# A change to a kernel

A Trainium2 kernel in Tile. Each change is traced through the code before it is run; then its result is given, and at the end why.

## The inputs

From the reference program:

~~~python
D_MODEL = 1024
BATCH = 1
SEQ = 256
DEPTH = 2
GRID_W = 64
CTX_LEN = 256
CHUNK = 128
GM_HEADS = 4
GM_HD = 64
GM_W = GM_HEADS * GM_HD
ATT_HEADS = 8
KV_HEADS = 2
HEAD_DIM = 64
Q_PER_KV = ATT_HEADS // KV_HEADS
ATT_W = ATT_HEADS * HEAD_DIM
KV_W = KV_HEADS * HEAD_DIM
WINDOW = 128
ROPE_BASE = 10000.0
SSM_HEADS = 4
SSM_HD = 64
SSM_W = SSM_HEADS * SSM_HD
SSM_GROUPS = 2
SSM_STATE = 128
BC_W = SSM_GROUPS * SSM_STATE
CONV_K = 5
XBC_W = SSM_W + 2 * BC_W
MIX_W = GM_W + ATT_W + SSM_W
IN_SIZES = (GM_W, GM_W, ATT_W, KV_W, KV_W, SSM_W, XBC_W, 2 * SSM_HEADS)
IN_W = 2 * GM_W + ATT_W + 2 * KV_W + SSM_W + XBC_W + 2 * SSM_HEADS
D_FF = 2816
N_EXPERTS = 8
TOP_K = 2
N_DENSE = (DEPTH + 1) // 2
N_MOE = DEPTH // 2
EPS = 1e-6
kernel_name = "hybrid_parallel_mixer_dit_trunk"
~~~

The reference program's inputs, by name, type and shape:

~~~text
x: float32 [1, 256, 1024]
c: float32 [1, 1024]
ctx: float32 [1, 256, 1024]
c_ctx: float32 [1024]
w_mod: float32 [2, 1024, 6144]
b_mod: float32 [2, 6144]
norm1_g: float32 [2, 1024]
norm2_g: float32 [2, 1024]
w_in: float32 [2, 1024, 2312]
w_out: float32 [2, 1024, 1024]
gm_v_g: float32 [2, 256]
gm_ws: float32 [2, 4, 128, 128]
gm_bs: float32 [2, 4, 128]
att_q_g: float32 [2, 64]
att_k_g: float32 [2, 64]
att_sink: float32 [2, 8]
ssm_conv_w: float32 [2, 5, 768]
ssm_conv_b: float32 [2, 768]
ssm_dt_bias: float32 [2, 2, 4]
ssm_a_log: float32 [2, 2, 4]
ssm_d: float32 [2, 4]
ssm_norm_g: float32 [2, 256]
ffn_w_gate: float32 [1, 1024, 2816]
ffn_w_up: float32 [1, 1024, 2816]
ffn_w_down: float32 [1, 2816, 1024]
moe_router: float32 [1, 1024, 8]
moe_w_gate: float32 [1, 8, 1024, 2816]
moe_w_up: float32 [1, 8, 1024, 2816]
moe_w_down: float32 [1, 8, 2816, 1024]
~~~

## The kernel

This version passes the check below. Parts that the changes do not touch are left out, as marked.

~~~python
import contextlib
from contextlib import ExitStack
import numpy as np
import concourse.bass as bass
import concourse.tile as tile
from concourse import mybir
F32 = mybir.dt.float32
F32R = mybir.dt.float32r
I32 = mybir.dt.int32
U32 = mybir.dt.uint32
AF = mybir.ActivationFunctionType
ALU = mybir.AluOpType
AX = mybir.AxisListType.X
PSUM = bass.MemoryType.PSUM
P = 128
D = 1024
KB = D // P
# ... lines 18 to 21 left out
NE = 8
# ... lines 23 to 25 left out
EPS = 1e-6
# ... lines 27 to 38 left out
NPARAM = 0
for _n, _w in (("b_mod", 2 * 48), ("g1", 2 * KB), ("g2", 2 * KB), ("conv_w", 2 * 6 * CONV_K), ("conv_b", 2 * 6),
               ("qg", 2), ("kg", 2), ("ssm_d", 2 * 2), ("ssm_g", 2 * 2), ("dt_bias", 2 * 8), ("a_log", 2 * 8),
               ("sink", 2 * 8)):
# ... lines 43 to 72 left out
    row, col = (t // 64).astype(f32), (t % 64).astype(f32)
# ... lines 74 to 83 left out
def pack(inp):
# ... lines 85 to 93 left out
    cT = np.zeros((P, KB, 38), f32)
    cT[:, :, 6] = a["c_ctx"].reshape(KB, P).T
    cT[:, :, 7] = a["c"][0].reshape(KB, P).T
    o["cT"] = cT
    o["consts"] = shape_constants()
    par = np.zeros((P, NPARAM), f32)
    def put(name, v):
        s, w = PARAMS[name]
        par[:, s:s + w] = v.reshape(P, w)
# ... lines 103 to 111 left out
    for n, src in (("dt_bias", "ssm_dt_bias"), ("a_log", "ssm_a_log"), ("sink", "att_sink")):
        put(n, np.broadcast_to(a[src].reshape(1, 16), (P, 16)))
    o["params"] = par
# ... lines 115 to 135 left out
    for j, n in enumerate(("moe_w_gate", "moe_w_up")):
        gu[:, :, :, :, :, j] = a[n][0].reshape(NE, 2, 4, P, NCH, 256).transpose(0, 4, 1, 3, 2, 5)
    mo[:, :, 2] = a["moe_w_down"][0].reshape(NE, NCH, 2, P, D).transpose(0, 1, 3, 2, 4).reshape(NE, NCH, P, 2048)
# ... lines 139 to 174 left out
def until(cond):
    while not cond():
        yield 0.5
class Weights:
# ... lines 179 to 184 left out
        self.raw, self.hl, self.at = {}, {}, {}
        self.land, self.ready = {}, {}
        self.queue = self.splits = 0.0
    def _load(self):
# ... lines 189 to 191 left out
        if isinstance(src, tuple):
            _, p, c, j = src
            src = net.d["moe"][0, c, j] if p == NE - 1 else net.d["moe"][bass.ds(net.expert(p), 1), c, j].rearrange("e p f -> p (e f)")
        pool, bufs = self.ring[self.at_ring]
        self.at_ring = (self.at_ring + 1) % len(self.ring)
        t = pool.tile([P, WW if pool is net.wp else 2048], F32, tag="raw", name="wraw", bufs=bufs)
        net.nc.sync.dma_start(t[:, :width], src)
        self.raw[i] = t
        self.at[i] = net.o.clk
# ... lines 201 to 207 left out
    def _split(self, halves=2):
# ... lines 209 to 216 left out
        if not self.half:
            n = self.nsplit % self.nhi
            self.nsplit += 1
            pool, bufs = (net.wp, 2) if n < 2 else (net.mp, self.nhi - 2)
            ww = WW if pool is net.wp else 2048
# ... lines 222 to 227 left out
        for h in range(self.half, min(n, self.half + halves)):
            cs = slice(width // n * h, width // n * (h + 1))
            nc.scalar.activation(hi[:, cs], t[:, cs], AF.Copy)
            nc.vector.tensor_tensor(lo[:, cs], t[:, cs], hi[:, cs].bitcast(F32), op=ALU.subtract)
# ... lines 232 to 261 left out
    def get(self, key):
        i = self.i_get
        assert self.items[i][0] == key, (self.items[i][0], key)
        self.i_get += 1
        self.advance(i)
        assert self.i_split > i, key
        if self.net.routed:
            self.net.o.clk = max(self.net.o.clk, self.ready[i] if self.items[i][3] else self.land[i])
        return self.hl[i] if self.items[i][3] else self.raw[i]
# ... lines 271 to 285 left out
class Net:
# ... lines 287 to 291 left out
    def dump(self, name, ap, src=slice(None)):
        if name in self.dbg:
            self.nc.sync.dma_start(self.dbg[name][:, src] if src != slice(None) else self.dbg[name], ap)
# ... lines 295 to 298 left out
    def bank(self, name="ps"):
        return self.pp.tile([P, 512], F32, tag="c", name=name, bufs=self.nc_banks)
# ... lines 301 to 304 left out
    def mm(self, out, l, r, start, stop):
        n = 1
        for x in r.shape[1:]:
            n *= x
        f = 1 if (l.dtype == F32R and n >= 256) else 4
        self.o.clk += f * max(n, 64) * 0.000422 + 0.002
        self.nc.tensor.matmul(out, l, r, start=start, stop=stop)
# ... lines 312 to 315 left out
    def c(self, name, a=0, b=None):
        o, w = CONSTS[name]
        t, o = (self.const, o) if o < NKEEP else (self.consta, o - NKEEP)
        return t[:, o + a:o + (w if b is None else b)]
    def par(self, name, a=0, b=None):
        o, w = PARAMS[name]
        return self.params[:, o + a:o + (w if b is None else b)]
    def col(self, name, i):
        o, _ = PARAMS[name]
        return self.params[:, o + i:o + i + 1]
    def rsqrt(self, ps, scale, n):
        nc = self.nc
        v, l, e = self.G(name="rs_v"), self.G(name="rs_l"), self.G(name="rs_e")
        nc.scalar.activation(v[:, :n], ps, AF.Identity, bias=self.eps, scale=scale)
        self.act_fn(l[:, :n], v[:, :n], AF.Ln)
        self.act_fn(e[:, :n], l[:, :n], AF.Exp, scale=-0.5)
# ... lines 332 to 335 left out
    def rsqrt_narrow(self, s, scale, n):
        nc = self.nc
        v, t, e = self.small([P, n], "nv"), self.small([P, n], "nl"), self.small([P, n], "ne")
        nc.vector.tensor_scalar(v, s, scale, EPS, op0=ALU.mult, op1=ALU.add)
        self.act_fn(t, v, AF.Ln)
        self.act_fn(e, t, AF.Exp, scale=-0.5)
# ... lines 342 to 345 left out
    def act_fn(self, out, in_, func, **kw):
        if func in (AF.Ln, AF.Exp):
            if self.table != "lnexp":
                self.load_table()
            self.table = "lnexp"
        else:
            self.table = func
        self.last_act = self.nc.scalar.activation(out, in_, func, **kw)
    def load_table(self):
        ins = getattr(self.last_act, "ins", self.last_act)
        if ins is None:
# ... lines 357 to 363 left out
    def mods(self, l, ns):
        ps = self.bulk("modp")
        for i, n in enumerate(ns):
# ... lines 367 to 369 left out
            halves = [self.w.get(("mod", l, n, h)) for h in range(2)]
            for h in range(2):
                for g in range(4):
                    self.mm(ps[32 * g:32 * g + 32, :], self.csil[:, 2 * g + h, 6 - 2 * i:38 - 2 * i],
# ... lines 374 to 378 left out
        rows = self.G(name="modrows")
        self.nc.scalar.activation(rows, ps, AF.Copy)
        self.o.spawn(self.mods_end(l, ns, rows), 1)
        yield
    def mods_end(self, l, ns, rows):
        nc = self.nc
        yield 0.8
        pt = self.bank("modt")
        for j in range(4):
            self.tp(pt[:, P * j:P * j + P], rows[:, P * j:P * j + P])
        m = self.modT[l]
        src = pt.rearrange("p (b g m) -> p b m g", b=4, g=4)
        for i, n in enumerate(ns):
            nc.vector.tensor_reduce(m[:, 4 * n:4 * n + 4, :], src[:, :, 2 * i:2 * i + 2, :], axis=AX, op=ALU.add)
        a, b = 4 * ns[0], 4 * ns[-1] + 4
        nc.vector.tensor_tensor(m[:, a:b, :], m[:, a:b, :],
                                self.par("b_mod", 48 * l + a, 48 * l + b).unsqueeze(2).to_broadcast([P, b - a, 2]), op=ALU.add)
        self.mods_done |= {(l, n) for n in ns}
    def norm(self, l, which, xready, halves=False):
# ... lines 398 to 406 left out
        last = KB - 2 if halves else KB
        for k in range(last):
            yield from until(lambda: all((k, s) in xready for s in range(2)))
# ... lines 410 to 419 left out
        m = self.modT[l]
        sc = None
# ... lines 422 to 426 left out
        def apply(ks, s, r):
            cs = slice(256 * s, 256 * s + 256)
            for k in ks:
                u = self.G(name="nu")
                nc.vector.scalar_tensor_tensor(u[:, cs], self.xT[k][:, cs], sc[:, k, s:s + 1], r, op0=ALU.mult, op1=ALU.mult)
                sh = m[:, a + k, s:s + 1]
                hi, lo = his[k][:, cs], los[k][:, cs]
                nc.scalar.activation(hi, u[:, cs], AF.Identity, bias=sh)
                if k % 2:
                    nc.scalar.activation(u[:, cs], u[:, cs], AF.Identity, bias=sh)
                    nc.gpsimd.tensor_tensor(lo, u[:, cs], hi.bitcast(F32), op=ALU.subtract)
                else:
                    nc.vector.scalar_tensor_tensor(lo, u[:, cs], sh, hi.bitcast(F32), op0=ALU.add, op1=ALU.subtract)
        if halves:
            for s in (1, 0):
                yield from until(lambda: all((k, s) in xready for k in (KB - 2, KB - 1)))
                c0 = 256 * s
                sq = sums(KB - 1, c0, c0 + 256)
                if s == 1:
# ... lines 446 to 448 left out
                    r1 = self.rsqrt(ps[:, c0:c0 + 256], 1.0 / D, 256)[:, :256]
                    if mods_in():
                        sc = self.scales(l, which)
            if sc is None:
                yield from until(mods_in)
                sc = self.scales(l, which)
# ... lines 455 to 458 left out
            r0 = self.rsqrt(ps[:, :256], 1.0 / D, 256)[:, :256]
# ... lines 460 to 464 left out
        r = self.rsqrt(ps, 1.0 / D, T)
        yield from until(mods_in)
        sc = self.scales(l, which)
# ... lines 468 to 472 left out
    def scales(self, l, which):
        sc = self.small([P, KB, 2], "sc")
        gain = self.par("g1" if which == 0 else "g2", KB * l, KB * l + KB)
        self.nc.vector.scalar_tensor_tensor(sc, self.modT[l][:, 24 * which + 8:24 * which + 16, :], 1.0,
                                            gain.unsqueeze(2).to_broadcast([P, KB, 2]), op0=ALU.add, op1=ALU.mult)
        return sc
# ... lines 479 to 492 left out
    def pair(self, l, ch, names, act, t0s):
        w = self.w.get(("win", l, ch))
        ps = [self.bulk(n) for n in names]
        if l == 1 and t0s == (0, 0) and self.fresh:
            self.fresh = False
            for a, b in ((CTX, T), (0, CTX)):
                yield from self.project([(ps[j][:, a:b], w, self.blockcol(j), a, b - a) for j in range(2)], act)
        else:
            yield from self.project([(ps[j][:, :T - t0s[j]], w, self.blockcol(j), t0s[j], T - t0s[j]) for j in range(2)], act)
        self.w.done()
        self.ps = ps
    def mixer_fg(self, l):
# ... lines 505 to 508 left out
        self.gvg = self.ka.tile([P, 256], F32, tag="gvg", name="gvg")
        self.gws = self.ka.tile([P, 4, P], F32, tag="gws", name="gws")
        self.gbs = self.ka.tile([P, 2, P], F32, tag="gbs", name="gbs")
        if l == 0:
            nc.sync.dma_start(self.const[:, 2 * P:], self.d["consts"][:, 2 * P:NKEEP])
            self.consta = self.ka.tile([P, NCONST - NKEEP], F32, name="consta")
            nc.sync.dma_start(self.consta, self.d["consts"][:, NKEEP:])
# ... lines 516 to 518 left out
        o.wait(lambda: self.act is not None)
# ... lines 520 to 530 left out
        for i, it in enumerate(order):
            if it == "m":
                ms.append(n)
                n += 1
                if len(ms) == 4 or order[i + 1:i + 2] != ["m"]:
                    yield from self.mods(l, ms)
                    ms = []
            else:
                yield from getattr(self, "fg_" + it.rstrip("0123"))(l, act, y0, *map(int, it[len(it.rstrip("0123")):]))
    def fg_kv(self, l, act, y0):
        yield from self.pair(l, 4, ("kp", "vp"), act, (0, 0))
# ... lines 542 to 546 left out
    def fg_q(self, l, act, y0, c):
        yield from self.pair(l, 2 + c, ("qp", "qp"), act, (y0, y0))
# ... lines 549 to 555 left out
    def fg_g(self, l, act, y0):
        nc = self.nc
        w = self.w.get(("wgd", l))
        dtp = self.small([P, TB, 8], "dtraw")
        for tp in range(2):
            g = self.G(name="gv") if tp >= y0 // CTX else None
            for i in range(2):
                t = 2 * tp + i
                ps = self.bulk("gvp")
                yield from self.gmlp_v(act, w, t, ps)
                nc.vector.tensor_copy(dtp[:, t, :], ps[:, 256:GD])
                if g is not None:
# ... lines 568 to 571 left out
    def fg_z(self, l, act, y0):
        yield from self.pair(l, 5, ("zp", "zp"), act, (y0, y0))
        self.sz = self.evac("z", y0)
    def fg_x(self, l, act, y0, c):
        c0 = CTX if (c == 2 and l == 1) else 0
        yield from self.pair(l, 6 + c, ("xbcp", "xbcp"), act, (c0, c0))
        for j in range(2):
            self.conv(2 * c + j, self.ps[j], c0)
        if all(t is not None for t in self.xbc):
# ... lines 581 to 583 left out
    def fg_u(self, l, act, y0):
        yield from self.pair(l, 0, ("gup", "gup"), act, (y0, y0))
# ... lines 586 to 594 left out
    def silus(self):
        yield 5.0
        sz = self.sz
        for t, c0 in zip(self.xbc, (0, 0, 0, 0, self.y0, self.y0)):
            self.act_fn(t[:, c0:], t[:, c0:], AF.Silu)
        self.late = True
        if sz is None:
            yield from until(lambda: self.sz is not None)
            yield 1.0
            sz = self.sz
        for z in sz:
            self.act_fn(z[:, self.y0:], z[:, self.y0:], AF.Silu)
        self.zdone = True
    def attentions(self, bs):
        for b in bs:
            yield from self.attention(b)
    def outproj(self, l):
# ... lines 612 to 615 left out
        def split():
            for i in order:
                yield from until(lambda: self.mix[i] is not None)
# ... lines 619 to 621 left out
                self.dump(f"mix{l}_{i}", self.mix[i][:, y0:], slice(y0, T))
# ... lines 623 to 627 left out
    def outproj_fg(self, l, his, los, order, lat_only):
        o, y0 = self.o, self.y0
        o.wait(lambda: len(his) == 8)
        if lat_only:
            self.kax.close()
            self.mk = self.pools.enter_context(self.tc.tile_pool(name="mk", bufs=1, side="right", reuse_waits="tile"))
# ... lines 634 to 636 left out
        for ch in range(4):
            w = self.w.get(("wout", l, ch))
            ps = [self.bulk("op") for _ in range(2)]
            cuts = ((CTX, T), (0, CTX)) if ch == 3 and not lat_only else ((y0, T),)
            for a, b in cuts:
                yield from self.project([(ps[j][:, a - y0:b - y0], w, self.blockcol(j, order), a, b - a) for j in range(2)], (his, los))
# ... lines 643 to 645 left out
    def residual(self, l, which, k, ps, y0, streams=(0, 1)):
        nc = self.nc
        for s in streams[y0 // CTX:]:
            xs = self.xT[k][:, 256 * s:256 * s + 256]
            nc.vector.scalar_tensor_tensor(xs, ps[:, 256 * s - y0:256 * s - y0 + 256], self.modT[l][:, 8 * which + k, s:s + 1], xs,
                                           op0=ALU.mult, op1=ALU.add)
            self.xready.add((k, s))
    def conv(self, blk, ps, c0):
# ... lines 654 to 659 left out
        acc = self.G(name="convacc")
        av = acc.rearrange("p (s t) -> p s t", t=256)[:, s0:, :]
        o = (l * 6 + blk) * CONV_K
        mid = CONV_K // 2
        nc.scalar.activation(acc[:, c0:], ps[:, :T - c0], AF.Identity, bias=self.col("conv_b", l * 6 + blk), scale=self.col("conv_w", o + mid))
        for t in (0, 1, 3, 4):
            nc.vector.scalar_tensor_tensor(av, xp[:, s0:, t:t + 256], self.col("conv_w", o + t), av, op0=ALU.mult, op1=ALU.add)
        self.xbc[blk] = acc
    def head_norm(self, ps, n, gcol):
# ... lines 669 to 674 left out
        pm = self.bank("hms")
# ... lines 676 to 680 left out
    def rope(self, dst):
        nc = self.nc
        pr = self.bank("rot")
# ... lines 684 to 698 left out
    def make_k(self, ps):
# ... lines 700 to 707 left out
        pw = self.bank("ksw")
        self.mm(pw, self.c("swap"), t, True, True)
        kd = [self.G(name=f"kd{i}") for i in range(2)]
        for kv in range(2):
            a, b = slice(64 * kv, 64 * kv + 64), slice(64 - 64 * kv, P - 64 * kv)
# ... lines 713 to 716 left out
    def make_v(self, vraw):
        yield 1.0
        pv = self.bank("vt")
# ... lines 720 to 725 left out
    def attention(self, b):
        nc, l, y0 = self.nc, self.l, self.y0
        kv = b // 2
        yield from until(lambda: self.k is not None and self.v is not None and self.q[b] is not None)
        qT, kd, vtok = self.q[b], self.k[kv], self.v
        out = self.G(name="att")
        hs = slice(8 * l + 2 * b, 8 * l + 2 * b + 2)
        def scores(s, qb):
# ... lines 734 to 737 left out
            for h in range(2):
                ps = self.pp.tile([P, 512], F32, tag="n", name="S", bufs=1) if h == self.SN else self.bank("S")
# ... lines 740 to 745 left out
            nm = self.small([P, 2], "nm", bufs=4)
            nc.vector.scalar_tensor_tensor(nm, mx, -0.125, self.nsink[:, hs], op0=ALU.mult, op1=ALU.min)
# ... lines 748 to 750 left out
            for h in range(2):
                p = self.G(name="prob")
                self.act_fn(p[:, :nk], S[h][:, :nk], AF.Exp, bias=nm[:, h:h + 1], scale=0.125, accum_out=sm[:, h:h + 1])
                pr.append(p)
            nc.vector.tensor_tensor(es, nm, self.nsink[:, hs], op=ALU.subtract)
            self.act_fn(es, es, AF.Exp)
# ... lines 757 to 761 left out
        def turned(s, qb, pr, PT):
            nk = 256 if s == 0 else 512
            for h in range(2):
                pt = self.bank("PTp")
# ... lines 766 to 770 left out
        def values(s, PT):
            po = self.bank("pv")
# ... lines 773 to 794 left out
    def gmlp_v(self, act, w, t, ps):
        whi, wlo = w
        his, los = act
        ts = slice(P * t, P * t + P)
        for k in range(KB):
            ws = slice(GD * k, GD * k + GD)
# ... lines 801 to 816 left out
    def gmlp_s(self):
        nc, y0 = self.nc, self.y0
        yield from until(lambda: self.late and self.zdone and all(t is not None for t in self.vh[y0 // CTX:]))
        gus, vh = self.gus, self.vh
        yield 1.0
        for t in vh[y0 // CTX:]:
            self.act_fn(t, t, AF.Gelu_apprx_tanh)
        for t in gus:
            self.act_fn(t[:, y0:], t[:, y0:], AF.Gelu_apprx_tanh)
        for t in range(y0 // CTX, 2):
            yield from self.gmlp_norm(vh[t])
        yield 4.0
        nt = (T - y0) // P
        for b in range(2):
            gu = gus[b]
            ps = self.bank("gs")
# ... lines 833 to 843 left out
    def ssd_dt(self, dtp):
        nc, l = self.nc, self.l
        x = self.small([P, TB, 8], "dtx")
        nc.vector.tensor_tensor(x, dtp, self.par("dt_bias", 8 * l, 8 * l + 8).unsqueeze(1).to_broadcast([P, TB, 8]), op=ALU.add)
        z = self.small([P, TB, 8], "dtz")
        nc.scalar.activation(z, x, AF.Abs)
        self.act_fn(z, z, AF.Exp, scale=-1.0)
# ... lines 851 to 864 left out
        nc.vector.tensor_tensor(da, dt, self.acoef[:, 8 * l:8 * l + 8].unsqueeze(1).to_broadcast([P, TB, 8]), op=ALU.mult)
        yield 6.5
        ps = self.bank("acp")
# ... lines 868 to 875 left out
        self.act_fn(eal, tot, AF.Exp)
        w = self.small([P, TB, 8], "wend", bufs=1)
        nc.vector.tensor_tensor(w, tot, ac, op=ALU.subtract)
        self.act_fn(w, w, AF.Exp)
# ... lines 880 to 882 left out
    def ssd(self):
        nc, l, y0 = self.nc, self.l, self.y0
        xbc = self.xbc
        yield from until(lambda: self.dtv is not None and self.late)
# ... lines 887 to 889 left out
        for lst, src in ((xt, 0), (bt, 2)):
            for pair in range(2):
                pt = self.bank("tok")
# ... lines 893 to 901 left out
        def scaled(src, coef, tb, d, name):
            o = self.ka.tile([P, 256], F32, tag=name, name=name, bufs=3)
# ... lines 904 to 908 left out
        for i in range(4):
# ... lines 910 to 914 left out
            xw = [scaled(xt, w, tbs[d], d, "xw") for d in range(2)]
            yield 2.0
            for d in range(2):
                tb = tbs[d]
                ps = self.bank("st")
                for g in range(2):
                    self.mm(ps[:, P * g:P * g + P], tok(bt, tb)[:, P * g:P * g + P], xw[d][:, P * g:P * g + P], True, True)
                S = self.ka.tile([P, 256], F32, tag="S", name="S", bufs=7)
                if prev[d] is None:
# ... lines 924 to 930 left out
        for tb in range(y0 // P, TB):
            ts = slice(P * tb, P * tb + P)
            yield 0.1
            pg = self.bank("Gp")
# ... lines 935 to 937 left out
            for d in range(2):
                tri = self.c("tri_b" if d else "tri_f")
                pa = self.bank("acB")
                for h in range(4):
                    self.mm(pa[:, P * h:P * h + P], da[:, tb, 4 * d + h:4 * d + h + 1].to_broadcast([P, P]), tri, True, True)
                gm = self.ka.tile([P, 2, P], F32, tag="gmask", name="gmask", bufs=2)
# ... lines 944 to 948 left out
                self.act_fn(seg, seg, AF.Exp)
# ... lines 950 to 955 left out
                if S is not None:
                    ce = self.G(name="ce")
                    self.act_fn(ce, pa, AF.Exp)
# ... lines 959 to 963 left out
            py = self.bank("y")
            for b in range(2):
                for i, (a, m) in enumerate(terms):
# ... lines 967 to 974 left out
    def ssd_gate(self):
        nc, l, y0 = self.nc, self.l, self.y0
        n = T - y0
        yield from until(lambda: self.ysb is not None and self.zdone)
# ... lines 979 to 986 left out
        ps = self.bank("gss")
# ... lines 988 to 995 left out
    def ffn_up(self, fs, act, mids, cuts=((0, T),)):
        ws, ps = [], []
        for f in fs:
            ws.append(self.w.get(("fgu", f)))
            ps.append((self.bulk("fg"), self.bulk("fu")))
        for a, b in cuts:
            last = b == cuts[-1][1]
            groups = [[i] for i in range(len(fs))] if last else [list(range(len(fs)))]
            for grp in groups:
                yield from self.project([(ps[i][j][:, a:b], ws[i], lambda t, k, j=j: t[:, D * j + P * k:D * j + P * k + P], a, b - a)
                                         for i in grp for j in range(2)], act)
                if last:
                    self.w.done()
                    self.ffn_mid(*ps[grp[0]], mids)
    def ffn_mid(self, pg, pu, mids):
        s = self.G(name="fsil")
        self.act_fn(s, pg, AF.Silu)
# ... lines 1013 to 1016 left out
    def ffn_down(self, l, g, mids, nf):
        his, los = [m[0] for m in mids[:nf]], [m[1] for m in mids[:nf]]
        del mids[:nf]
        for ch in range(4):
            w = self.w.get(("fdn", g, ch))
            ps = [self.bulk("fd") for _ in range(2)]
            cuts = ((CTX, T), (0, CTX)) if ch == 3 and g == 2 else ((0, T),)
            for a, b in cuts:
                yield from self.project([(ps[j][:, a:b], w, self.blockcol(j), a, b - a) for j in range(2)], (his, los))
# ... lines 1026 to 1047 left out
    def plan(self):
# ... lines 1049 to 1080 left out
        for g, fs in enumerate((range(9), range(9, 17), range(17, 22))):
# ... lines 1082 to 1092 left out
        for kind, p, c in self.steps():
            for i in (range(2) if kind == "gu" else (2,)):
                key = (kind, p, c, i) if kind == "gu" else (kind, p, c)
                it.append((key, ("moe", p, c, i), 2048, self.wide(p) + (p == 0)))
        return it
    def phase_a(self):
        o = self.o
        o.fg(self.mods(0, [0, 1, 2, 3]))
        for l in range(2):
# ... lines 1102 to 1113 left out
            o.wait(lambda: self.act is not None)
            act, mids = self.act, []
            seq, n1 = self.mods_seq()
            for g, (fs, nf) in enumerate(((range(9), 8), (range(9, 17), 8), (range(17, 22), 6))):
# ... lines 1118 to 1136 left out
    def latent_norm(self, l, xready):
        nc = self.nc
        ps = self.pp.tile([P, 512], F32, tag="n", name="ssq", bufs=1)
        yield from until(lambda: all((l, j) in self.mods_done for j in range(6, 10)))
        sc, shift = self.scales(l, 1), self.modT[l][:, 24:32, :]
        self.hs = [(sc[:, k, 1:2], shift[:, k, 1:2]) for k in range(KB)]
        rt = [self.bank("rt") for _ in range(2)]
# ... lines 1144 to 1147 left out
        nc.vector.tensor_tensor(self.wr, self.wr, sc[:, :, 1:2].to_broadcast([P, KB, NE]), op=ALU.mult)
        for k in range(KB):
            yield from until(lambda: (k, 1) in xready)
# ... lines 1151 to 1156 left out
        r = self.rsqrt(ps[:, :LAT], 1.0 / D, LAT)
# ... lines 1158 to 1164 left out
        yield from until(lambda: self.accset)
        self.hr = [self.mk.tile([P, D], F32, name=f"hr{t}") for t in range(2)]
        for t in range(2):
            nc.scalar.activation(self.hr[t], self.acc[:, t, :], AF.Copy, scale=rc[:, t:t + 1])
        self.logits = L
    def route(self):
# ... lines 1171 to 1182 left out
        self.act_fn(dv, dv, AF.Exp)
# ... lines 1184 to 1191 left out
        for i, o in enumerate((o1, o2)):
# ... lines 1193 to 1198 left out
        pc = self.bank("pos")
        both = self.mask.rearrange("p t e -> p (t e)")
# ... lines 1201 to 1212 left out
        nc.vector.scalar_tensor_tensor(key, cnt, float(NE), i8, op0=ALU.mult, op1=ALU.subtract)
# ... lines 1214 to 1233 left out
        self.gate = places(self.gatee, "gate")
        nc.vector.tensor_copy(self.gate[:, :, NE:NE + 1], self.gate[:, :, 0:1])
# ... lines 1236 to 1250 left out
    def prelude(self, l):
        nc = self.nc
        self.accset = False
        self.mod5row = self.mk.tile([P, D], F32, name="mod5row")
        self.acc = self.mk.tile([P, 2, D], F32, name="acc")
        for q in range(2):
            yield from until(lambda: (l, 10 + q) in self.mods_done)
            pt = self.bank("m5")
            for j in range(4):
                self.mm(pt[:, P * j:P * j + P], self.modT[l][:, 40 + 4 * q + j, 1:2].to_broadcast([P, P]), self.c("ident"), True, True)
            nc.scalar.activation(self.mod5row[:, 512 * q:512 * q + 512], pt, AF.Copy)
        for q in range(2):
            yield from until(lambda: all((4 * q + j, 1) in self.xready for j in range(4)))
            yield 1.5
            for t in range(2):
                pt = self.bank("xT")
                for j in range(4):
                    self.tp(pt[:, P * j:P * j + P], self.xT[4 * q + j][:, CTX + P * t:CTX + P * t + P])
                nc.scalar.activation(self.acc[:, t, 512 * q:512 * q + 512], pt, AF.Copy)
        self.accset = True
    def expert(self, p):
        if p not in self.ex_reg:
            self.ex_reg[p] = self.nc.values_load(self.regs[:, p:p + 1], engines=[mybir.EngineType.SP], min_val=0, max_val=NE - 1)
        return self.ex_reg[p]
    def gather(self, g):
        nc = self.nc
        places = self.GROUPS[g]
        m = len(places)
        wide = self.wide(places[0])
        assert len({self.slots(p) for p in places}) == 1
        ns = self.slots(places[0])
        oh = [self.mp.tile([P, 192], F32, tag="oh", name="oh", bufs=2) for _ in range(2)]
        for i, p in enumerate(places):
            for t in range(2):
                nc.vector.tensor_scalar(oh[t][:, ns * i:ns * i + ns], self.c("iota", 0, ns),
                                        self.pos0[:, t, 0:1] if p == NE - 1 else self.pos[:, t, p:p + 1], None, op0=ALU.is_equal)
        yield 1.5
        if wide:
            x = self.mp.tile([P, 2, KB, P], F32R, tag="xw", name="xw", bufs=2)
        else:
            x = self.mp.tile([P, m, KB, self.slots(places[0])], F32, name=f"xs{g}", bufs=1)
        n = m * self.slots(places[0])
        nk = min(KB, 512 // n if n != 192 else 2)
        for k in range(0, KB, nk):
            ps = self.bank("xe")
            for j in range(nk):
                for t in range(2):
                    self.mm(ps[:, n * j:n * j + n], self.hr[t][:, P * (k + j):P * (k + j) + P], oh[t][:, :n], t == 0, t == 1)
            src = ps[:, :n * nk].rearrange("p (j i s) -> p i j s", j=nk, i=m)
            h = self.mp.tile([P, nk, P], F32, tag="xsum", name="h", bufs=self.YB) if wide else None
            for j in range(nk):
                sc, sh = self.hs[k + j]
                nc.scalar.activation(h[:, j, :] if wide else x[:, :, k + j, :], src[:, 0, j, :] if wide else src[:, :, j, :], AF.Identity,
                                     scale=sc, bias=sh)
            if wide:
                self.split(x[:, 0, k:k + nk, :], x[:, 1, k:k + nk, :], h)
            yield 1.0
        for i, p in enumerate(places):
# ... lines 1309 to 1315 stand in the diff
        for t in range(2):
            nc.vector.tensor_scalar(oh[:, t, :].rearrange("p (a b) -> p a b", b=n), self.c("iota", 0, n).unsqueeze(1).to_broadcast([P, P // n, n]),
                                    self.pos0[:, t, 0:1] if p == NE - 1 else self.pos[:, t, p:p + 1], None, op0=ALU.is_equal)
        yield 1.5
# ... lines 1320 to 1331 stand in the diff
    CAPS = (160, 128, 128, 64, 64, 64, 32, 32)
    GROUPS = ((7,), (1,), (3, 4, 5), (0,), (6, NE), (2,))
    AHEAD = {(7, 2): 1, (7, 3): 2, (1, 6): 3, (1, 8): 4, (0, 6): 5}
    RUNS = ((None, (4, 0)), (1, (6, 11)), (0, (6, 11)), (2, (4, 11)), (None, (2, 0)))
    SMALL = ((7, 6), (3, 4, 5))
    def rounds(self):
        small = [[(p, c) for p in ps for c in range(NCH)] for ps in self.SMALL]
        out = []
        for p, counts in self.RUNS:
            n = NCH if p is not None else max(counts)
            for i in range(n):
                ns = [q.pop(0) for q, m in zip(small, counts) for _ in range(m * (i + 1) // n - m * i // n)]
                out.append(((p, i) if p is not None else None, ns))
        assert not any(small)
        return out
    def steps(self):
        pw, pn, out = None, [], []
        for w, ns in self.rounds() + [(None, [])]:
            out += [("gu", *w)] if w else []
            out += [("dn", *pw)] if pw else []
            for m in (32, 64):
                out += [("gu", *x) for x in ns if self.slots(x[0]) == m] + [("dn", *x) for x in pn if self.slots(x[0]) == m]
            pw, pn = w, ns
        return out
    def slots(self, p):
        return 32 if p == NE else min(self.CAPS[p], P)
    def wide(self, p):
        return self.slots(p) == P
    def tiled(self, ps, x, w, ws, a, z):
        m = x.shape[-1]
        n = (ws.stop - ws.start) * m // P
        for g in range(P // m):
            self.mm(ps[m * g:m * g + m, :n], x, w[:, ws.start + n * g:ws.start + n * g + n], a, z)
            if g:
                self.o.clk -= 4 * n * 0.000422
    def tiled_up(self, ps, x, w, k):
        for g in range(2):
            r = 64 * (k % 2) + 32 * g
            ws = 512 * (k % 4) + 256 * g
            self.mm(ps[r:r + 32, :256], x[:, k, :], w[:, ws:ws + 256], k < 2, k >= KB - 2)
            if g or k % 2:
                self.o.clk -= 4 * 256 * 0.000422
    def narrow_mid(self, ps, m):
        v = self.mp.tile([P, 256], F32, tag=f"mid{m}", name="mid", bufs=2 if m == 32 else 1)
        self.nc.scalar.activation(v, ps[:, :256], AF.Copy)
        return v
    def turn(self, pt, at, v, m):
        for j in range(2):
            b = v[:, P * j:P * j + P]
            if m == 32:
                self.mm(pt[:, at + 64 * j:at + 64 * j + 64], b, self.sel, True, True)
            else:
                self.tp(pt[:, at + P * j:at + P * j + P], b)
    def turned(self, pt, at, m):
        src = pt[:, at:at + 4 * m].rearrange("p (j g s) -> p j g s", j=2, g=2)
        s = self.mp.tile([P, 2, m], F32, tag=f"silx{m}", name="silx", bufs=5 if m == 32 else 4)
        self.act_fn(s, src[:, :, 0, :], AF.Silu)
        self.nc.vector.tensor_tensor(s, s, src[:, :, 1, :], op=ALU.mult)
        return s
# ... lines 1391 to 1398 stand in the diff
        pw, pn = None, []
        for w, ns in self.rounds() + [(None, [])]:
            for x in ([w] if w else []) + ns:
                o.wait(lambda: x[0] in self.xe)
                if x in self.AHEAD:
                    o.spawn(self.gather(self.AHEAD[x]), 2)
            held, late = [], 0
            if w:
                p, c = w
                x = self.xe[p]
                if p == 0:
                    o.wait(lambda: NE in self.xe)
                ps = self.pp.tile([P, 512], F32, tag="gu", name="gu", bufs=2)
                for i in range(2):
                    t = self.w.get(("gu", p, c, i))
                    for kk in range(4):
                        k = 4 * i + kk
                        for j, (u, v) in enumerate(((x[0], t[0]), (x[1], t[0]), (x[0], t[1]))):
                            self.mm(ps, u[:, k, :], v[:, 512 * kk:512 * kk + 512], k == 0 and j == 0, k == KB - 1 and j == 2)
                    if p == 0:
                        held.append(t[2])
                        late += 1
                        self.w.hi_done()
                    else:
                        self.w.done()
                    yield
                sil = self.mp.tile([P, 256], F32, tag="sil", name="sil", bufs=1)
                self.act_fn(sil, ps[:, :256], AF.Silu)
                nc.vector.tensor_tensor(sil, sil, ps[:, 256:], op=ALU.mult)
            if pw:
                t = self.down(*pw[:4])
                if late or pw[0] == 0:
                    late += 1
                    self.w.hi_done()
                else:
                    self.w.done()
                yield
# ... lines 1436 to 1448 left out
            for m in (32, 64):
                for p, c in ns:
# ... lines 1451 to 1454 left out
                    for i in range(2):
                        t = self.w.get(("gu", p, c, i))
                        for k in range(4 * i, 4 * i + 4):
                            if m == 32:
                                self.tiled_up(ps, x, t, k)
                            else:
                                self.tiled(ps, x[:, k, :], t, slice(512 * (k % 4), 512 * (k % 4) + 512), k == 0, k == KB - 1)
# ... lines 1462 to 1469 left out
            if sx is not None:
                mids.insert(0, (NE, w[1], 32, sx))
            if mids:
                pt, at = self.bank("mTx"), 0
# ... lines 1474 to 1477 left out
            if w:
                pm = self.bank("mT")
                for j in range(2):
                    self.tp(pm[:, P * j:P * j + P], sil[:, P * j:P * j + P])
                mh = self.mp.tile([P, 256], F32R, tag="mh", name="mh", bufs=1)
                ml = self.mp.tile([P, 256], F32R, tag="ml", name="ml", bufs=1)
# ... lines 1484 to 1494 left out
    def down(self, p, c, mh, ml):
        a, z = c == 0, c == NCH - 1
        if a:
            self.py[p] = [self.pp.tile([P, 512], F32, tag="py", name="py", bufs=2) for _ in range(2)]
        w = self.w.get(("dn", p, c))
        for j in range(2):
            js = slice(P * j, P * j + P)
            for i, (u, v) in enumerate(((mh, w[0]), (ml, w[0]), (mh, w[1]))):
                for n in range(2):
                    ws = slice(D * j + 512 * n, D * j + 512 * n + 512)
                    self.mm(self.py[p][n], u[:, js], v[:, ws], a and j == 0 and i == 0, z and j == 1 and i == 2)
        if c == NCH - 2 and p:
            self.o.spawn(self.onehot(p), 1)
        if z and p:
            self.o.spawn(self.finishes(p), 1)
        return w
    def down_rest(self, w, c, mx):
        nc = self.nc
        ps = self.bank("pyx")
        for j in range(2):
            self.tiled(ps, mx[:, j, :], w, slice(D * j, D * j + D), j == 0, j == 1)
        if c == 0:
            self.py[NE] = self.mp.tile([P, 256], F32, name="rest", bufs=1)
            nc.vector.tensor_copy(self.py[NE], ps[:, :256])
        else:
            nc.vector.tensor_tensor(self.py[NE], self.py[NE], ps[:, :256], op=ALU.add)
        if c == NCH - 2:
            self.o.spawn(self.onehot(0), 1)
            self.o.spawn(self.onehot(NE), 1)
        if c == NCH - 1:
            self.o.spawn(self.finishes(0), 1)
    def down_small(self, p, c, mx):
        if c == 0:
            self.py[p] = self.pp.tile([P, 512], F32, tag="pys" if self.slots(p) == 64 else "pyx", name="pys", bufs=1)
        w = self.w.get(("dn", p, c))
        for j in range(2):
            self.tiled(self.py[p], mx[:, j, :], w, slice(D * j, D * j + D), c == 0 and j == 0, c == NCH - 1 and j == 1)
        self.w.done()
        if c == NCH - 2:
            self.o.spawn(self.onehot(p), 1)
# ... lines 1535 to 1575 stand in the diff
        nc, tc = self.nc, self.tc
        rv = nc.values_load(self.regs[:, 2 * NE:2 * NE + 1], min_val=0, max_val=LAT)
        with tc.If(rv > 0):
            with tc.For_i(0, NE, 1) as e:
                more = nc.values_load(self.regs[:, bass.ds(e + NE, 1)], min_val=0, max_val=LAT)
                with tc.If(more > 0):
                    self.overflow_of(bass.ds(e, 1))
            rest = nc.values_load(self.regs[:, 2 * NE + 1:2 * NE + 2], min_val=0, max_val=LAT)
            with tc.If(rest > 0):
                self.overflow_of(slice(0, 1), P)
            for t in range(2):
                nc.sync.dma_start(self.out[P * t:P * t + P, :], self.acc[:, t, :])
    def overflow_of(self, e, past=0):
        nc, hr = self.nc, self.hr
        pe = self.small([P, 2], "ope")
        ge = self.small([P, 2], "oge")
        for t in range(2):
            if past:
                nc.vector.tensor_scalar(pe[:, t:t + 1], self.pos2[:, t, e], -float(past), None, op0=ALU.add)
            else:
                nc.vector.tensor_copy(pe[:, t:t + 1], self.pos2[:, t, e])
            nc.vector.tensor_copy(ge[:, t:t + 1], self.gatee[:, t, e])
        oh = self.mp.tile([P, 2, P], F32, tag="ooh", name="ooh", bufs=1)
        for t in range(2):
            nc.vector.tensor_scalar(oh[:, t, :], self.c("iota"), pe[:, t:t + 1], None, op0=ALU.is_equal)
        pt = self.bank("oohT")
        for t in range(2):
            nc.tensor.transpose(pt[:, P * t:P * t + P], oh[:, t, :], self.c("ident"))
        ohT = self.mp.tile([P, 2, P], F32, tag="oohT", name="oohT", bufs=1)
        nc.vector.tensor_copy(ohT.rearrange("p a b -> p (a b)"), pt[:, :256])
        xe = self.mp.tile([P, KB, P], F32, tag="oxe", name="oxe", bufs=1)
        for q in range(2):
            ps = self.bank("oxp")
            for j in range(4):
                k = 4 * q + j
                for t in range(2):
                    self.mm(ps[:, P * j:P * j + P], hr[t][:, P * k:P * k + P], oh[:, t, :], t == 0, t == 1)
            for j in range(4):
                sc, sh = self.hs[4 * q + j]
                nc.scalar.activation(xe[:, 4 * q + j, :], ps[:, P * j:P * j + P], AF.Identity, scale=sc, bias=sh)
        py = [self.pp.tile([P, 512], F32, tag="py", name="py", bufs=2) for _ in range(2)]
        for c in range(NCH):
# ... lines 1618 to 1622 left out
            ps = self.bank("ogu")
            for k in range(KB):
                self.mm(ps, xe[:, k, :], w[k // 4][:, 512 * (k % 4):512 * (k % 4) + 512], k == 0, k == KB - 1)
            s = self.mp.tile([P, 256], F32, tag="sil", name="sil", bufs=3)
            self.act_fn(s, ps[:, :256], AF.Silu)
            nc.vector.tensor_tensor(s, s, ps[:, 256:], op=ALU.mult)
            pt2 = self.bank("omT")
            for j in range(2):
                nc.tensor.transpose(pt2[:, P * j:P * j + P], s[:, P * j:P * j + P], self.c("ident"))
            m = self.mp.tile([P, 256], F32, tag="om", name="om", bufs=1)
            nc.scalar.activation(m, pt2[:, :256], AF.Copy)
            for j in range(2):
                for n in range(2):
                    self.mm(py[n], m[:, P * j:P * j + P], w[2][:, D * j + 512 * n:D * j + 512 * n + 512],
                            c == 0 and j == 0, c == NCH - 1 and j == 1)
        y = self.mp.tile([P, D], F32, tag="y", name="y", bufs=1)
        for n in range(2):
            cs = slice(512 * n, 512 * n + 512)
            nc.vector.tensor_tensor(y[:, cs], py[n], self.mod5row[:, cs], op=ALU.mult)
        for t in range(2):
            for n in range(2):
                cs = slice(512 * n, 512 * n + 512)
                pz = self.bank("osc")
                self.mm(pz, ohT[:, t, :], y[:, cs], True, True)
                nc.vector.scalar_tensor_tensor(self.acc[:, t, cs], pz, ge[:, t:t + 1], self.acc[:, t, cs],
                                               op0=ALU.mult, op1=ALU.add)
    ng = 33
    MSA, MSB = "", "pa"
    def ordered(self, engines):
        E = mybir.EngineType
        m = dict(p=E.PE, d=E.DVE, a=E.Activation, g=E.Pool, s=E.SP)
        return self.tc.manual_schedule(engines={m[x] for x in engines}) if engines else contextlib.nullcontext()
    def run(self):
        tc, nc, d = self.tc, self.nc, self.d
        self.nraw, self.nhi = self.NRAW, 2
        self.mods_done = set()
        self.table = self.last_act = None
        self.routed = False
        self.ex_reg = {}
        self.hn = None
        with tc.tile_pool(name="keep", bufs=1) as keep, ExitStack() as self.pools, ExitStack() as self.kax, tc.tile_pool(name="sm", bufs=2) as self.sp, \
# ... lines 1664 to 1687 stand in the diff
                for k in range(KB):
                    nc.scalar.dma_start(self.xT[k], d["xT"][:, k, :])
                self.o.spawn(self.norm(0, 0, {(k, s) for k in range(KB) for s in range(2)}), 1)
                with self.ordered(self.MSA):
                    self.phase_a()
                self.kax.close()
                if self.stop in ("mix0", "ffn0", "mix1"):
                    return
                self.route()
            self.nc_banks = 2
            with tc.tile_pool(name="psB", bufs=2, space=PSUM, reuse_waits="tile") as self.pp, \
                    tc.tile_pool(name="mp", bufs=2, reuse_waits="tile") as self.mp:
                self.w.nhi, self.w.nsplit = self.HL_B, 2
                self.w.more(self.mp, self.MPRAW)
                with self.ordered(self.MSB):
                    self.o.fg(self.experts())
                    self.o.drain()
            with tc.tile_pool(name="psC", bufs=2, space=PSUM) as self.pp, tc.tile_pool(name="ov", bufs=1) as self.mp:
                self.overflow()
def build(tc, d, out, dbg=None, stop=None):
    Net(tc, d, out, dbg, stop).run()
def kernel(**inputs):
    import concourse.bacc as bacc
    from concourse.bass_utils import run_bass_kernel_spmd
    nc = bacc.Bacc("TRN2", target_bir_lowering=False, num_devices=1)
    arrays, aps = {}, {}
    for name, a in pack(inputs).items():
        arrays[f"in_{name}_dram"] = a
        aps[name] = nc.dram_tensor(f"in_{name}_dram", a.shape, mybir.dt.from_np(a.dtype), kind="ExternalInput").ap()
    out = nc.dram_tensor("out_0_dram", (LAT, D), F32, kind="ExternalOutput").ap()
    with tile.TileContext(nc) as tc:
        build(tc, aps, out)
    r = run_bass_kernel_spmd(nc, [arrays], core_ids=[0])
    return r.results[0]["out_0_dram"].reshape(1, LAT, D)
~~~

## The check

Each version is built for the chip and then run in the instruction-level simulator with its race detector on. The run must end, and the outputs must be finite and agree with the reference within bounds. A version can fail by a data race, a semaphore race, a deadlock, NaN or inf, wrong values, a read of memory that it has not written, or a refusal by the build. The simulator fills memory that was never written with NaN and refuses most reads of bytes that still belong to an earlier tile. Tile gives a tile its slot at its first write; tiles of one tag take their slots in the order in which the code first writes them, while other ready work may be reordered; a deadlock over slots is found when the kernel is built. The race detector takes semaphore waits and drains, with what follows from them, as order. Queue order serves between TensorE's matmuls and transposes, except in the row-tile case below; on another engine it does not order a compute instruction's write after an earlier compute instruction's read, whatever the distance. It also counts as data races, when nothing orders them, two engines on one PSUM bank and 32-partition quadrant, reads included; two matmuls from different row tiles of one tiling mode into one bank and quadrant; and two Pool instructions in which different Q7 cores both read or both write the same 16 partitions, the cores being counted from each operand's start partition. A wait on an engine's compute instruction covers its earlier compute instructions. Most reads of SBUF or PSUM bytes last written under another tensor's name are refused, padding included.

## Change 1, to the kernel above

~~~diff
--- before.py
+++ after.py
@@ -1309,7 +1309,7 @@
             self.xe[p] = (x[:, 0], x[:, 1]) if wide else x[:, i]
     def onehot(self, p):
         nc = self.nc
-        yield from until(lambda: len(self.ohT) < 2)
+        yield from until(lambda: len(self.ohT) < 3)
         self.ohT[p] = None
         oh = self.mp.tile([P, 2, P], F32, tag="oh1", name="oh1", bufs=1)
         n = self.slots(p)
@@ -1320,12 +1320,12 @@
         pt = self.bank("ohT")
         for t in range(2):
             self.tp(pt[:, P * t:P * t + P], oh[:, t, :])
-        ohT = self.mp.tile([P, 2, P], F32R, tag="ohT", name="ohT", bufs=2)
+        ohT = self.mp.tile([P, 2, P], F32R, tag="ohT", name="ohT", bufs=3)
         nc.scalar.activation(ohT.rearrange("p a b -> p (a b)"), pt[:, :256], AF.Copy)
         yield 1.0
         self.ohT[p] = ohT
     SU = 4.0
-    YB, YH = 1, 1
+    YB = 1
     NRAW, MKRAW = 4, 5
     MPRAW, HL_B, LAG, NS = 3, 2, 6.0, 2
     PIECE, LANDS, SPLIT = 2.45, 4.8, 1.15
@@ -1391,8 +1391,9 @@
     def experts(self):
         nc, o = self.nc, self.o
         self.xe, self.ohT, self.py = {}, {}, {}
-        self.finishing = False
+        self.finishing = [False, False]
         self.ndone = 0
+        self.last = self.steps()[-1][1]
         self.sel = self.mp.tile([P, 64], F32, name="sel", bufs=1)
         nc.vector.tensor_tensor(self.sel, self.c("ident", 0, 64), self.c("swap", 0, 64), op=ALU.add)
         o.spawn(self.gather(0), 2)
@@ -1535,41 +1536,49 @@
         if c == NCH - 1:
             self.o.spawn(self.finishes(p), 1)
     def finishes(self, p):
-        yield from until(lambda: not self.finishing)
-        self.finishing = True
         for q in (p, NE) if p == 0 else (p,):
+            kind = self.wide(q)
+            yield from until(lambda: not self.finishing[kind])
+            self.finishing[kind] = True
             yield from self.finish(q)
-        self.finishing = False
+            self.finishing[kind] = False
     def finish(self, p):
         nc = self.nc
         m = self.slots(p)
         parts = P // m
         w = 512 if m > 32 else 256
-        yield from until(lambda: self.ohT.get(p) is not None)
-        ohT = self.ohT[p]
-        for n in range(2 if m == P else 1):
-            yh, yl = (self.mp.tile([P, 512], F32R, tag=nm, name=nm, bufs=self.YH) for nm in ("yh", "yl"))
+        wide = m == P
+        if wide:
+            f = self.mp.tile([P, 2, KB, P], F32R, tag="xw", name="fin", bufs=2).rearrange("p a k s -> p (a k s)")
+            ys = [(f[:, 1024 * n:1024 * n + 512], f[:, 1024 * n + 512:1024 * n + 1024]) for n in range(2)]
+        else:
+            ys = [tuple(self.mp.tile([P, 512], F32R, tag=nm, name=nm, bufs=1) for nm in ("yh", "yl"))]
+        for n, (yh, yl) in enumerate(ys):
             y = self.mp.tile([P, 512], F32, tag="xsum", name="y", bufs=self.YB)
-            if m == P:
+            if wide:
                 nc.vector.tensor_tensor(y, self.py[p][n], self.mod5row[:, 512 * n:512 * n + 512], op=ALU.mult)
             else:
                 for g in range(parts):
                     rows = slice(m * g, m * g + m)
                     nc.vector.tensor_tensor(y[rows, :w], self.py[p][rows, :w], self.mod5row[rows, w * g:w * g + w], op=ALU.mult)
             self.split(yh[:, :w], yl[:, :w], y[:, :w])
-            yield 3.0
-            for g in (n,) if m == P else range(parts):
-                cs = slice(w * g, w * g + w)
-                rows = slice(m * g, m * g + m) if parts > 1 else slice(0, P)
-                for t in range(2):
-                    pz = self.bank("sc")
-                    for i, v in enumerate((yh, yl)):
-                        self.mm(pz[:, :w], ohT[rows, t, :], v[rows, :w], i == 0, i == 1)
-                    nc.vector.scalar_tensor_tensor(self.acc[:, t, cs], pz[:, :w], self.gate[:, t, p:p + 1], self.acc[:, t, cs],
-                                                   op0=ALU.mult, op1=ALU.add)
-                    if self.ndone == NE:
-                        nc.sync.dma_start(self.out[P * t:P * t + P, cs], self.acc[:, t, cs])
-                    yield 1.0
+        yield 3.0
+        yield from until(lambda: self.ohT.get(p) is not None)
+        ohT = self.ohT[p]
+        if p == self.last:
+            yield from until(lambda: self.ndone == NE)
+        for g in range(D // w):
+            cs = slice(w * g, w * g + w)
+            rows = slice(0, P) if wide else slice(m * g, m * g + m)
+            for t in range(2):
+                pz = self.bank("sc")
+                for i, v in enumerate(ys[g if wide else 0]):
+                    self.mm(pz[:, :w], ohT[rows, t, :], v[rows, :w], i == 0, i == 1)
+                nc.vector.scalar_tensor_tensor(self.acc[:, t, cs], pz[:, :w], self.gate[:, t, p:p + 1], self.acc[:, t, cs],
+                                               op0=ALU.mult, op1=ALU.add)
+                if p == self.last:
+                    nc.sync.dma_start(self.out[P * t:P * t + P, cs], self.acc[:, t, cs])
+                yield 1.0
         del self.ohT[p]
         self.ndone += 1
     def overflow(self):
@@ -1664,24 +1673,25 @@
                 tc.tile_pool(name="w", bufs=2) as self.wp:
             self.const = keep.tile([P, NKEEP], F32, name="const")
             self.params = keep.tile([P, NPARAM], F32, name="params")
-            self.csil = keep.tile([P, KB, 38], F32, name="csil")
             self.eps = keep.tile([P, 1], F32, name="eps")
-            self.modT = [keep.tile([P, 48, 2], F32, name=f"modT{l}") for l in range(2)]
+            self.modT = [None, keep.tile([P, 48, 2], F32, name="modT1")]
             self.wr = keep.tile([P, KB, NE], F32, name="wr")
-            self.acoef = keep.tile([P, 16], F32, name="acoef")
-            self.nsink = keep.tile([P, 16], F32, name="nsink")
-            nc.scalar.dma_start(self.csil, d["cT"])
-            self.act_fn(self.csil, self.csil, AF.Silu)
-            nc.scalar.dma_start(self.params, d["params"])
-            nc.scalar.dma_start(self.const[:, :2 * P], d["consts"][:, :2 * P])
-            nc.vector.memset(self.eps, EPS)
-            self.act_fn(self.acoef, self.par("a_log"), AF.Exp)
-            nc.vector.tensor_scalar(self.acoef, self.acoef, -1.0, None, op0=ALU.mult)
-            nc.vector.tensor_scalar(self.nsink, self.par("sink"), -1.0, None, op0=ALU.mult)
             self.nb, self.nc_banks = 4, 3
             self.w = Weights(self, self.plan(), self.nraw, self.nhi)
             with tc.tile_pool(name="psA", bufs=4, space=PSUM) as self.pp, tc.tile_pool(name="g", bufs=self.ng) as self.gp:
                 self.ka = self.kax.enter_context(tc.tile_pool(name="keepA", bufs=1))
+                self.csil = self.ka.tile([P, KB, 38], F32, name="csil")
+                self.modT[0] = self.ka.tile([P, 48, 2], F32, name="modT0")
+                self.acoef = self.ka.tile([P, 16], F32, name="acoef")
+                self.nsink = self.ka.tile([P, 16], F32, name="nsink")
+                nc.scalar.dma_start(self.csil, d["cT"])
+                self.act_fn(self.csil, self.csil, AF.Silu)
+                nc.scalar.dma_start(self.params, d["params"])
+                nc.scalar.dma_start(self.const[:, :2 * P], d["consts"][:, :2 * P])
+                nc.vector.memset(self.eps, EPS)
+                self.act_fn(self.acoef, self.par("a_log"), AF.Exp)
+                nc.vector.tensor_scalar(self.acoef, self.acoef, -1.0, None, op0=ALU.mult)
+                nc.vector.tensor_scalar(self.nsink, self.par("sink"), -1.0, None, op0=ALU.mult)
                 self.gb = self.kax.enter_context(tc.tile_pool(name="act", bufs=2 * KB))
                 self.xpp = self.kax.enter_context(tc.tile_pool(name="xp", bufs=2))
                 self.xT = [self.G(name=f"xT{k}") for k in range(KB)]
~~~

### Trace

**Step 1. Hunks.**
- H1, `onehot`: the gate goes from `len(self.ohT) < 2` to `< 3`.
- H2: tag `ohT` in `mp` goes from 2 to 3 slots; `YH` is removed.
- H3, `experts`: `finishing` becomes a pair of flags; `self.last = self.steps()[-1][1]`.
- H4, `finishes`: one lock per kind (wide, narrow), taken per `q`.
- H5, `finish`: a wide finish stages `yh`/`yl` in a tile `fin` of tag `xw`; both products come before the wait for `ohT`; the stores to `out` move from `ndone == NE` to `p == self.last`. Touches tags `xw`, `xsum`, `yh`, `yl`, PSUM tags `c`, `py`, and `acc`.
- H6, `run`: `csil`, `modT[0]`, `acoef`, `nsink` move from `keep` to `keepA`; the opening loads move below `Weights(...)`.

**Step 2. Places and `self.last`.** `slots` gives wide for p = 0, 1, 2, 64 for 3, 4, 5, and 32 for 6, 7, NE. The queues in `rounds`: 22 items for (7, 6), counts 4+6+6+4+2 = 22; 33 for (3, 4, 5), counts 11+11+11 = 33. So NCH = 11, and `assert not any(small)` holds. The last run `(None, (2, 0))` has n = 2 and pops (6, 9), (6, 10). The closing round emits `("dn", 6, 10)`, so `self.last` = 6.

**Step 3. The `ndone == NE` wait.** Finishes run for 7, 1, 3, 4, 0, NE, 5, 2, 6: nine in all, so place 6 needs 8 others, and NE = 8. Place 6 waits holding `finishing[False]`. Can a narrow finish still be outstanding behind that lock?
- Rounds: 0–3 prologue, 4–14 p=1, 15–25 p=0, 26–36 p=2, 37–38 tail.
- `finishes(0)` is spawned by `down_rest` at c = 10, about round 26; NE takes the narrow lock after finish 0 ends.
- `dn (5, 10)` and `dn (2, 10)` fall in round 37, `dn (6, 10)` in round 39. Finish 5 is spawned two rounds earlier, polls with `until` from then on, and NE has had eleven rounds to clear.
- Finish 2 uses `finishing[True]`, which 6 does not hold.

The order in which spawned generators are polled is left out. On the printed lines 5 takes the lock before 6 exists.

**Step 4. `ohT` entries.** At the tail: `onehot(5)` and `onehot(2)` at round 36, `onehot(6)` at round 38. Three entries at most; the gate admits the third, and `bufs=3` matches. If all three are held, only the finishes of 5 and 2 must end, and neither depends on 6. Each entry is deleted after its reads are traced, so a fourth write follows the reads of the tile it replaces.

**Step 5. Tag `xw`, two slots, now shared.** Gathers that allocate it: group 1 (place 1, at (7, 2)), group 3 (place 0, at (1, 6), round 10), group 5 (place 2, at (0, 6), round 21). The sequence of first writes:
1. x1, read by `gu` in rounds 4–14.
2. x0, round 10, read in rounds 15–25. Live: x1, x0.
3. fin1, round 15 (`down` at c = 10). x1's last reader, `gu (1, 10)`, is in round 14, so its slot frees. Live: x0, fin1.
4. x2, round 21, needs fin1's slot. Are fin1's readers traced before x2's writes? The finish lasts `3.0` plus 4 × `1.0` clock units. A wide round holds 24 `gu` and 12 `down` matmuls of n = 512 at 0.218 each, 7.8 units before any narrow work, so six rounds exceed 45 units. `ohT[1]` is made from round 14, with at most entry 7 beside it. The reads come first.
5. fin0, round 26, takes x0's slot (last `gu (0, 10)`, round 25). Lines 1436–1448, which serve NE during p = 0, are left out; NE's activations come from `xs4`, group `(6, NE)`.
6. fin2, round 37, takes a slot freed by fin0 or x2.

Never more than two live. A gather's `xw` is allocated and first written within that gather, while the other slot holder has all its writes behind it. No cycle appears.

**Step 6. Layout of `fin`.** [128, 2, 8, 128] flattens to 2048 float32r. n = 0: hi 0:512, lo 512:1024; n = 1: hi 1024:1536, lo 1536:2048. `self.split(yh[:, :512], yl[:, :512], ...)` writes all four ranges under the name `fin` before `yield 3.0`; the matmuls read `ys[g]` afterwards. Nothing of the old `xw` bytes is read. The dtype is the one `yh`, `yl` had.

**Step 7. Loop indices.** Wide: w = 512, `D // w` = 2, g = 0, 1, `cs` 0:512 and 512:1024, paired with `py[p][g]`. m = 64: 2 trips, equal to `parts` = 2. m = 32: w = 256, 4 trips, `parts` = 4, rows 0:32 to 96:128. Same coverage of 1024 columns as before.

**Step 8. Tag `xsum`, one slot.** `y` for n = 0 is written, split, then `y` for n = 1 is allocated, with no yield between. Its write waits on the release after the ScalarE and second reader of the split, both traced earlier. `h` in `gather` is also written and split without a yield. Each tile is consumed before the next is traced, so two concurrent finishes cannot interlock here. `yh`/`yl` with `bufs=1` now serve narrow finishes only, one at a time under the lock.

**Step 9. Interleaved scatter, PSUM tag `c`, 2 banks.** Each `pz` gets `start` at i = 0, stop at i = 1, and its VectorE read before the `yield 1.0`. Narrow groups use different row tiles, each into its own `pz` tile; the Trainium skill, "PSUM — Partial Sum Buffer", warns that row tiles collide in one bank. A reused bank is written only after the release that follows the VectorE read, which itself waits on the earlier matmul. `py` is read earlier than before, which only frees its two slots sooner.

**Step 10. `acc` and `out`.** Wide and narrow finishes add into the same `acc` tile; Tile tracks these accesses. Place 6 begins its adds after 8 finishes are traced, and each store follows its own last add: 4 × 2 stores cover [256, 1024] once. `overflow` rewrites `out` as before.

**Step 11. H6, lifetimes.** `kax.close()` runs in `outproj_fg` when `lat_only`, which serves the latent-only layer 1. Are the moved tiles read later?
- `acoef` (`ssd_dt`) and `nsink` (`attention`) feed `mix`, all traced before `len(his) == 8`.
- `modT[0]`: last use is layer 0's `ffn_down` residual. `latent_norm`, `prelude` and layer 1's `residual` use `modT[1]`, still in `keep`.
- `csil` is read in `mods`. Printed callers: `phase_a` start and `mixer_fg`; the `mods_seq` schedule in layer 0's FFN calls it too. The order list and `mods_seq` are left out; no printed call comes after the close.

The `csil` load and Silu still precede `self.mods(0, ...)`; `params` is loaded before `Exp` of `a_log`.

**Step 12. Space.** Per partition the move frees 1216 + 384 + 64 + 64 = 1728 bytes from `keep`; the third `ohT` slot adds 1024. Phase B shrinks by about 700 bytes; phase A holds the same bytes in another pool. `fin` adds none.

**Step 13. Weighing.** No fault follows from the printed lines. The riskiest new access is `fin` in the two-slot tag `xw`; it is closed by `AHEAD` placing gather 5 at `(0, 6)`, six rounds after fin1, and by the full write in `self.split`. Remaining doubt lies in the unprinted `mods` order and generator polling. The version is expected to pass.

Verdict before the run: it passes the check (chance of passing: 72 in 100).

### Result

The version passed the check. It also gave the right result on a Trainium2 chip.

## Why change 1 passed

A near version failed with a data race:

~~~text
PsumBankConflict: PSUM bank conflict (core 0): PE WRITE(sc_9677) and the earlier PE WRITE(sc_9677) both use PSUM bank 0, partitions 0-31, and nothing orders them: the earlier instruction is PE instruction #5310 and engine PE is only synchronized with PE instructions through #5292. PSUM collision: two Tensor Engine matmuls from different row tiles (stationary operands at SBUF partitions 0 and 32, tiling mode 32x128) write the same PSUM bank quadrant (partitions 0-127 and 0-127) without ordering. The PE array runs different row tiles of one tiling mode concurrently; on trn2 this is NRT error 1004 (PSUM_COLLISION) at 4 or more fp32 columns per matmul and silently wrong sums at 1-2 columns.
[cut]
~~~

From that version to this one (the hunks that bear on the fault; 2 others are left out):

~~~diff
--- before.py
+++ after.py
@@ -1568,13 +1568,12 @@
         if p == self.last:
             yield from until(lambda: self.ndone == NE)
-        for n in range(2):
-            cs = slice(512 * n, 512 * n + 512)
+        for g in range(D // w):
+            cs = slice(w * g, w * g + w)
+            rows = slice(0, P) if wide else slice(m * g, m * g + m)
             for t in range(2):
                 pz = self.bank("sc")
-                for g in range(512 * n // w, 512 * (n + 1) // w):
-                    rows = slice(0, P) if wide else slice(m * g, m * g + m)
-                    for i, v in enumerate(ys[n if wide else 0]):
-                        self.mm(pz[:, w * g - 512 * n:w * g - 512 * n + w], ohT[rows, t, :], v[rows, :w], i == 0, i == 1)
-                nc.vector.scalar_tensor_tensor(self.acc[:, t, cs], pz, self.gate[:, t, p:p + 1], self.acc[:, t, cs],
+                for i, v in enumerate(ys[g if wide else 0]):
+                    self.mm(pz[:, :w], ohT[rows, t, :], v[rows, :w], i == 0, i == 1)
+                nc.vector.scalar_tensor_tensor(self.acc[:, t, cs], pz[:, :w], self.gate[:, t, p:p + 1], self.acc[:, t, cs],
                                                op0=ALU.mult, op1=ALU.add)
                 if p == self.last:
~~~

The most fragile place is the scatter of a 32-slot place (7, 6, NE). There `w` = 256, and `rows = slice(m * g, m * g + m)` puts the stationary operand `ohT[rows, t, :]` at partitions 0, 32, 64 and 96. These are four row tiles, each writing PSUM partitions 0-127.

The message and the Trainium skill, "PSUM — Partial Sum Buffer", agree on the rule: different row tiles of one tiling mode must not write one bank and quadrant unordered. Queue order on TensorE does not cover them.

The near version took `pz = self.bank("sc")` outside `for g in range(512 * n // w, 512 * (n + 1) // w)`. For n = 0, g = 0 and g = 1 wrote columns 0:256 and 256:512 of one tile. That matches the message: `sc_9677` on both sides, operands at partitions 0 and 32. The place is likely 7, the first 32-slot finish. That version on a chip: not run.

Here `pz` is taken inside `for g in range(D // w)`, so each tile serves one `g`. Live tiles of tag `c` hold different banks. A reused bank waits for the release after the `scalar_tensor_tensor` that read `pz[:, :w]`, and that read waits for its matmuls. The kernel before the change had the same nesting.

The trace in hindsight. Step 9 decided it: each row tile goes "into its own `pz` tile". Step 13 ranked `fin` riskiest, while the near failure lies in the scatter.

Step 5 is false in "with at most entry 7 beside it". `onehot(3)` is spawned in round 14 with `onehot(1)`, at `dn (3, 9)`. `onehot(7)` follows in round 15. That makes three entries, which `< 3` admits.

Steps 3, 5, 6, 8 and 11 rested on left-out lines: generator polling, the NE path, `split`, the `mods` order and the caller of `lat_only`. The pass settles for these inputs that there was no lock or slot deadlock, and that no late read of the moved tiles did harm.

To carry over. When a loop of matmuls is re-nested and its stationary operand starts at a partition that depends on the loop index, check that the PSUM tile is allocated inside that loop. Disjoint columns of one bank do not separate row tiles.
